# A change to a kernel

A Trainium2 kernel in raw Bass. Each change is traced through the code before it is run; then its result is given, and at the end why.

## The inputs

From the reference program:

~~~python
D_MODEL = 1024
BATCH = 1
SEQ = 1024
DEPTH = 1
HEAD_DIM = 64
NSA_HEADS = 8
NSA_KV_HEADS = 2
NSA_GROUP = NSA_HEADS // NSA_KV_HEADS
CMP_LEN = 32
CMP_STRIDE = 16
CMP_HIDDEN = 256
SEL_BLOCK = 64
SEL_TOPN = 16
NSA_WINDOW = 512
SEL_QBLK = 64
FORCE_SCORE = 1e4
DIL_PAIRS = ((128, 1), (512, 4), (2048, 16))
N_DIL_GROUPS = 3
DIL_HEADS_PER_GROUP = 4
DIL_HEADS = N_DIL_GROUPS * DIL_HEADS_PER_GROUP
QBLK = 128
NUM_BUCKETS = 32
REL_MAX_DIST = 2048
N_BIAS_HEADS = NSA_HEADS + DIL_HEADS
N_EXPERT_GROUPS = 4
EXPERTS_PER_GROUP = 8
N_EXPERTS = N_EXPERT_GROUPS * EXPERTS_PER_GROUP
TOPK_IN_GROUP = 2
D_EXPERT = 512
MOE_ROW_BLOCK = 256
RMS_EPS = 1e-6
NSA_Q_W = NSA_HEADS * HEAD_DIM
NSA_KV_W = 3 * 2 * NSA_KV_HEADS * HEAD_DIM
NSA_GATE_W = 3 * NSA_HEADS
DIL_QKV_W = 3 * DIL_HEADS * HEAD_DIM
MERGE_W = 2 * D_MODEL
IN_W = NSA_Q_W + NSA_KV_W + NSA_GATE_W + DIL_QKV_W + MERGE_W
NSA_OUT_W = NSA_HEADS * HEAD_DIM
DIL_OUT_W = DIL_HEADS_PER_GROUP * HEAD_DIM
def setup_inputs(seed: int = 0) -> dict:
    key = jax.random.key(seed)
    ks = jax.random.split(key, 24)
    def nrm(k, shape, s):
        return jax.random.normal(k, shape, jnp.float32) * s
    return {
        "x": nrm(ks[0], (BATCH, SEQ, D_MODEL), 1.0),
        "c": nrm(ks[1], (BATCH, D_MODEL), 1.0),
        "rel_bias": nrm(ks[2], (NUM_BUCKETS, N_BIAS_HEADS), 0.2),
        "ada_w": nrm(ks[3], (DEPTH, D_MODEL, 6 * D_MODEL), D_MODEL ** -0.5),
        "ada_b": nrm(ks[4], (DEPTH, 6 * D_MODEL), 0.01),
        "norm1": 1.0 + nrm(ks[5], (DEPTH, D_MODEL), 0.02),
        "norm2": 1.0 + nrm(ks[6], (DEPTH, D_MODEL), 0.02),
        "w_in": nrm(ks[7], (DEPTH, D_MODEL, IN_W), D_MODEL ** -0.5),
        "cmp_pos": nrm(ks[8], (DEPTH, 2, CMP_LEN, HEAD_DIM), 0.1),
        "cmp_w1": nrm(ks[9], (DEPTH, 2, CMP_LEN * HEAD_DIM, CMP_HIDDEN), (CMP_LEN * HEAD_DIM) ** -0.5),
        "cmp_w2": nrm(ks[10], (DEPTH, 2, CMP_HIDDEN, HEAD_DIM), CMP_HIDDEN ** -0.5),
        "w_up_nsa": nrm(ks[11], (DEPTH, NSA_OUT_W, D_MODEL), NSA_OUT_W ** -0.5),
        "w_up_dil": nrm(ks[12], (DEPTH, DIL_OUT_W, D_MODEL), DIL_OUT_W ** -0.5),
        "w_o": nrm(ks[13], (DEPTH, D_MODEL, D_MODEL), D_MODEL ** -0.5),
        "router_wg": nrm(ks[14], (DEPTH, D_MODEL, N_EXPERT_GROUPS), D_MODEL ** -0.5),
        "router_bg": nrm(ks[15], (DEPTH, N_EXPERT_GROUPS), 0.01),
        "router_we": nrm(ks[16], (DEPTH, D_MODEL, N_EXPERTS), D_MODEL ** -0.5),
        "router_be": nrm(ks[17], (DEPTH, N_EXPERTS), 0.01),
        "exp_w1": nrm(ks[18], (DEPTH, N_EXPERTS, D_MODEL, D_EXPERT), D_MODEL ** -0.5),
        "exp_w3": nrm(ks[19], (DEPTH, N_EXPERTS, D_MODEL, D_EXPERT), D_MODEL ** -0.5),
        "exp_w2": nrm(ks[20], (DEPTH, N_EXPERTS, D_EXPERT, D_MODEL), D_EXPERT ** -0.5),
        "norm_f": 1.0 + nrm(ks[21], (D_MODEL,), 0.02),
    }
def setup_inputs(seed=0):
    import zlib
    import numpy as np
    out = dict(_drawn_inputs(seed))
    spreads = {}
    factors = {'norm1': 2.962,
     'router_bg': 60.8,
     'router_be': 13.49,
     'norm_f': 7.519,
     'norm2': 2.945,
     'cmp_pos': 3.398}
    for name, (base, spread) in spreads.items():
        noise = np.random.default_rng([zlib.crc32(name.encode()), seed]).standard_normal(out[name].shape)
        drawn = base * np.exp(spread * noise) if base else spread * noise
        out[name] = __import__('jax').numpy.asarray(drawn.astype(out[name].dtype))
    for name, factor in factors.items():
        out[name] = (out[name] * factor).astype(out[name].dtype)
    return out
~~~

## The kernel

This version passes the check below. Parts that the changes do not touch are left out, as marked.

~~~python
from contextlib import ExitStack
import numpy as np
import concourse.bass as bass
from concourse import mybir
ALU = mybir.AluOpType
ACT = mybir.ActivationFunctionType
F32 = mybir.dt.float32
I32 = mybir.dt.int32
U32 = mybir.dt.uint32
AX = mybir.AxisListType.X
P = 128
BANK = 512
D = 1024
KD = D // P
S = 1024
NT = S // P
DH = 64
NSA_H, NSA_KV = 8, 2
DIL_G, DIL_H = 3, 4
# ... lines 20 to 23 left out
CMP_LEN, CMP_STRIDE, CMP_HID = 32, 16, 256
NC = (S - CMP_LEN) // CMP_STRIDE + 1
LP = CMP_LEN // 2
# ... lines 27 to 45 left out
R_Q, R_CK, R_CV, R_SK, R_WK, R_DQ = 0, 512, 640, 768, 896, 1024
# ... lines 47 to 104 left out
        self.sem, self.n = sem, 0
# ... lines 106 to 111 left out
class Core:
# ... lines 113 to 121 left out
        self.vecT = self.sbuf(ctx, "vecT", [P, 104])
# ... lines 123 to 133 left out
        self.d_v = dram("d_v", (DIL_G, S, DIL_H * DH))
# ... lines 135 to 138 left out
    def sbuf(self, ctx, name, shape, dt=F32):
        return ctx.enter_context(self.nc.sbuf_tensor("sb_" + name, shape, dt))
    def sem(self, name):
        sem = self.stage.enter_context(self.nc.semaphore(name))
        self.stage_sems.append(sem.num)
        return sem
# ... lines 145 to 148 left out
    def clear_semaphores(self, numbers):
        with self.nc.Block() as block:
            @block.gpsimd
            def _(pool):
                first = min(numbers)
                while first <= max(numbers):
                    last = first
# ... lines 156 to 165 left out
def stage_condition_and_norm(k, hT, room, oT, hold, vD, ahead):
    nc = k.nc
    with ExitStack() as mem:
# ... lines 169 to 226 left out
        def _(act):
# ... lines 228 to 250 left out
            for t in range(3):
                if t == 2:
                    act.wait_ge(s_vecT, 1)
                    act.activation(k.cond[:, :], k.vecT[:, 0:8], ACT.Silu).then_inc(s_cond, 1)
# ... lines 255 to 272 left out
        def _(dve):
            dve.wait_ge(s_vecps, 1)
            dve.tensor_copy(k.vecT[:, :], k.psum[:, 0, 0:104]).then_inc(s_vecT, 1)
# ... lines 276 to 396 left out
RG = 3 * NSA_H // 2
RV = 2 * P + RG
# ... lines 399 to 418 left out
def stage_projections(k, hT, vS, vD, gates, room, kc, vc, spare, ahead, g2row):
    nc = k.nc
    with ExitStack() as mem:
# ... lines 422 to 427 left out
        w1c = room[:, 0:2 * LP * CMP_HID].rearrange("p (a l n) -> p a l n", a=2, l=LP)
        w2c = room[:, 2 * LP * CMP_HID:].rearrange("p (a c d) -> p a c d", a=2, c=2)
# ... lines 430 to 438 left out
        vflat = vD[:, :, :, :, :].rearrange("p g t h d -> p (g t h d)")
        tok = [vflat[:, i * half_k:(i + 1) * half_k].rearrange("p (k t) -> p k t", k=KD // 2) for i in range(3)] + [
            spare[:, 4:6, :].rearrange("p a t -> p (a t)").rearrange("p (k t) -> p k t", k=KD // 2)]
        quarter = lambda a, b: hT[:, a * KD // 2:(a + 1) * KD // 2, b * BANK:(b + 1) * BANK]
        stage = [ahead.b_sel[1][x][:, :].rearrange("p (a b) -> p a b", a=2) for x in range(2)]
        wva = ahead.b_win_all[:, 0:KD * RV].rearrange("p (k c) -> p k c", k=KD)
        wvy = sb("wvy", [P, KD, RV])
        wvd = sb("wvd", [P, 2, KD, 256])
        graw = ahead.graw
        kT2 = spare[:, 0:4, :].rearrange("p (a h) t -> p a h t", a=2)
        blk = ahead.keys_all[:, 0:2 * LP * NSA_KV * NC].rearrange("p (a l c) -> p a l c", a=2, l=LP)
        act1 = ahead.gelu
        s_store = [k.sem(f"b_store{i}") for i in range(2)]
        s_tab, s_ones, s_cw = k.s_tables, k.sem("b_ones"), k.sem("b_cmp_weights")
        s_wv = [k.sem(f"b_wv{i}") for i in range(2)]
# ... lines 454 to 460 stand in the diff
            "zero", "blocks", "hidden", "gelu", "out_ps", "out", "tables"))
        s_gates = k.sem("b_gates")
        w_in = k.w_in[0].rearrange("(k p) n -> p k n", p=P)
        pairs = [(col + 2 * P * i, col + 2 * P * i + gap, row + 2 * P * i, scale)
                 for col, gap, row, n, scale in RUNS for i in range(n)]
        npairs = len(pairs)
        CMP_PAIR = [p[2] for p in pairs].index(R_CK)
        M1, M2, M6, M5, M7, M3, M4 = range(7)
        done = lambda g, i: 7 * g + i + 1
        bank = lambda g, i: (7 * g + i) % 8
        C11, U2, U5, C22, U3, C12, C21 = range(7)
        used = lambda g, i: 7 * g + i + 1
        last_use = {M6: U2, M5: U5, M7: U3, M2: C11, M3: C12, M4: C21}
        HT, HK = NT // 2, KD // 2
# ... lines 475 to 490 stand in the diff
        vbank = lambda v, i: 4 + (7 * v + i + 2) % 4
        vdone = lambda v, i: 7 * v + i + 1
        vused = lambda v, i: 7 * v + i + 1
        def stores_of(c, v):
            return sum(1 for w in range(v + 1) if set_of(w, c) > 0)
        block = k.block(mem)
        @block.sync
        def _(sp):
            for g, (col, col2, row, scale) in enumerate(pairs):
                if g == 0:
                    continue
                if g >= 2:
# ... lines 503 to 508 stand in the diff
                for c in (C11, C22, C12, C21):
# ... lines 510 to 516 stand in the diff
                    for br, row in ((0, R_SK), (1, R_WK)):
                        for x in range(2):
                            sp.dma_start(ahead.keys[DH * x:DH * (x + 1), br, :, :],
# ... lines 520 to 535 stand in the diff
            tables = spread_bias(pool, k, s_tab)
            pool.memset(vS[:, :, :, DH:DH + 1], 1.0).then_inc(s_ones, 1)
            pool.memset(kc[:, :, :], 0.0).then_inc(s_zero, 1)
            pool.memset(vc[:, :, :], 0.0).then_inc(s_zero, 1)
            pool.wait_ge(s_zero, 2)
            pool.memset(vc[0:NC, :, DH:DH + 1], 1.0).then_inc(s_zero, 1)
            for kv in range(2):
                pool.wait_ge(s_store[kv], 16 * (CMP_PAIR + 1))
                src = k.d_qk[R_CK + P * kv:R_CK + P * (kv + 1), :].rearrange("(h d) t -> d h t", d=DH)
                pool.dma_start(kT2[0:DH, kv], src).then_inc(s_kT, 16)
                pool.dma_start(kT2[DH:P, kv, :, 0:S - 1], src[:, :, 1:S]).then_inc(s_kT, 16)
            pool.wait_ge(s_kT, 64)
            for kv in range(2):
                for lp in range(LP):
                    src = kT2[:, kv, :, 2 * lp:2 * lp + CMP_STRIDE * (NC - 1) + 1:CMP_STRIDE]
# ... lines 551 to 559 stand in the diff
        def _(act):
            for g, (col, col2, row, scale) in enumerate(pairs):
                act.wait_ge(s_done, done(g, M1))
                if g >= 1:
                    act.wait_ge(s_used, used(g - 1, U2))
                act.activation(m1, k.psum[:, bank(g, M1), :], ACT.Copy, scale=scale).then_inc(s_m1, 1)
                if g == CMP_PAIR:
                    c0 = C_DIL + 2 * DILW
                    for dst, lo, hi in ((wva[:, :, 0:P], C_SELV, C_SELV + P), (wva[:, :, P:RV], C_WINV, C_GATE + RG),
                                        (wvy[:, :, 0:256], c0, c0 + 256), (wvy[:, :, 256:RV], C_GATE + RG, C_DIL)):
                        act.dma_start(dst, w_in[:, :, lo:hi]).then_inc(s_wv[0], 16)
                    for n in range(2):
                        act.dma_start(wvd[:, n], w_in[:, :, c0 + 256 * (n + 1):c0 + 256 * (n + 2)]).then_inc(s_wv[1], 16)
                act.wait_ge(s_used, used(g, C12))
                act.dma_start(k.d_qk[row:row + P, :], stage[0].rearrange("p a b -> p (a b)")).then_inc(s_store[0], 16)
# ... lines 575 to 584 stand in the diff
                if v >= 1:
                    act.wait_ge(s_vused, vused(v - 1, U2))
                act.copy(vm1[:, 0:n], k.psum[:, vbank(v, M1), 0:n]).then_inc(s_vm1, 1)
                if v == SPLIT:
                    for kv in range(2):
                        for hc in range(2):
                            act.wait_ge(s_hid, 2 * kv + hc + 1)
                            act.activation(act1[:, kv, hc, :], k.psum[:, 2 * kv + hc, 0:NSA_KV * NC], ACT.Gelu_apprx_tanh
                                           ).then_inc(s_gelu, 1)
# ... lines 594 to 599 stand in the diff
                dve.wait_ge(s_w[g % 2], 32 * (g // 2 + 1))
                if g >= 2:
                    dve.wait_ge(s_done, done(g - 2, M3))
                a11, a12, a21, a22 = (wq[g % 2][s][:, 4 * h:4 * h + 4, :] for s in range(2) for h in range(2))
                s1, s2, s3, s4 = (sums[:, g % 2, i] for i in range(4))
                dve.tensor_tensor(s1, a21, a22, ALU.add).then_inc(s_sums, 1)
                dve.wait_ge(s_sums, 4 * g + 1)
                dve.tensor_tensor(s2, s1, a11, ALU.subtract).then_inc(s_sums, 1)
                dve.tensor_tensor(s3, a11, a21, ALU.subtract).then_inc(s_sums, 1)
                dve.wait_ge(s_sums, 4 * g + 2)
                dve.tensor_tensor(s4, a12, s2, ALU.subtract).then_inc(s_sums, 1)
            weight_sums(0)
            dve.tensor_tensor(tok[0], quarter(0, 1), quarter(0, 0), ALU.subtract).then_inc(s_tok, 1)
            dve.wait_ge(s_tok, 1)
            dve.tensor_tensor(tok[1], quarter(1, 1), tok[0], ALU.subtract).then_inc(s_tok, 1)
            dve.tensor_tensor(tok[2], quarter(1, 1), quarter(0, 1), ALU.subtract).then_inc(s_tok, 1)
            dve.wait_ge(s_tok, 2)
            dve.tensor_tensor(tok[3], quarter(1, 0), tok[1], ALU.subtract).then_inc(s_tok, 1)
            for g, (col, col2, row, scale) in enumerate(pairs):
                add = lambda dst, i, src: dve.scalar_tensor_tensor(dst, k.psum[:, bank(g, i), :], scale, src,
                                                                   ALU.mult, ALU.add).then_inc(s_used, 1)
                def store(x, b, i, src):
                    dst, split = rows_out(x, b, row)
                    dve.scalar_tensor_tensor(dst, split(k.psum[:, bank(g, i), :]), scale, split(src), ALU.mult, ALU.add
                                             ).then_inc(s_used, 1)
                dve.wait_ge(s_m1, g + 1)
                dve.wait_ge(s_done, done(g, M2))
# ... lines 627 to 629 left out
                dve.wait_ge(s_done, done(g, M6))
                if g >= 1:
                    dve.wait_ge(s_used, used(g - 1, C21))
                add(u2, M6, m1)
                dve.wait_ge(s_used, used(g, U2))
                dve.wait_ge(s_done, done(g, M5))
                add(u5, M5, u2)
                dve.wait_ge(s_used, used(g, U5))
                dve.wait_ge(s_done, done(g, M7))
                if g >= 1:
                    dve.wait_ge(s_store[1], 16 * g)
                store(1, 1, M7, u5)
                add(u3, M7, u2)
                if g + 1 < npairs:
                    weight_sums(g + 1)
                dve.wait_ge(s_done, done(g, M3))
                store(0, 1, M3, u5)
                dve.wait_ge(s_used, used(g, U3))
                dve.wait_ge(s_done, done(g, M4))
                store(1, 0, M4, u3)
            def v_sums(grp):
                a11, a12, a21, a22 = (x[grp][:, HK * h:HK * (h + 1)] for x in (vx, vy) for h in range(2))
                dve.wait_ge(s_wv[grp], (64, 32)[grp])
                sem = s_vsums[grp]
                dve.tensor_tensor(s1s[grp], a21, a22, ALU.add).then_inc(sem, 1)
# ... lines 655 to 662 stand in the diff
                grp, t = divmod(v, HT)
                n = width[grp]
                ps = lambda i: k.psum[:, vbank(v, i), 0:n]
                heads = lambda a: a[:, 0:256].rearrange("p (h d) -> p h d", d=DH)
                def add(dst, i, src):
                    dve.tensor_tensor(dst, ps(i), src, ALU.add).then_inc(s_vused, 1)
                def put(c, i, src):
                    tile = t + out_tile[c]
                    if grp == 0:
                        cols = slice(RG, 2 * RG) if c in (C21, C22) else slice(0, RG)
                        dve.tensor_tensor(graw[:, tile, cols], ps(i)[:, 256:RV], src[:, 256:RV], ALU.add)
                    if set_of(v, c) == 0:
                        dve.tensor_tensor(vS[:, tile, :, 0:DH], heads(ps(i)), heads(src), ALU.add).then_inc(s_vused, 1)
# ... lines 676 to 685 stand in the diff
                    dve.wait_ge(s_vused, vused(v - 1, C21))
                add(u2_, M6, m1_)
                dve.wait_ge(s_vused, vused(v, U2))
                dve.wait_ge(s_v, vdone(v, M5))
                add(u5_, M5, u2_)
                dve.wait_ge(s_vused, vused(v, U5))
                dve.wait_ge(s_v, vdone(v, M7))
                put(C22, M7, u5_)
                add(u3_, M7, u2_)
                if v == 1:
                    for x in range(2):
                        dve.wait_ge(s_store[x], 16 * npairs)
                    v_sums(1)
                if v == HT:
                    dve.wait_ge(s_zero, 3)
                    dve.wait_ge(s_o, 1)
                    for x in range(2):
                        dve.tensor_copy(kc[DH * x:DH * (x + 1), x, :], k.psum[0:DH, 0, 0:NSA_KV * NC]).then_inc(s_out, 1)
# ... lines 704 to 707 left out
                dve.wait_ge(s_v, vdone(v, M3))
                put(C12, M3, u5_)
                dve.wait_ge(s_vused, vused(v, U3))
                dve.wait_ge(s_v, vdone(v, M4))
                put(C21, M4, u3_)
        @block.tensor
        def _(pe):
            def product(g, i, w, x):
                n = 7 * g + i
                if n >= 8:
                    was, j = divmod(n - 8, 7)
                    pe.wait_ge(s_m1 if j == M1 else s_used, was + 1 if j == M1 else used(was, last_use[j]))
                for kk in range(KD // 2):
                    mm = pe.matmul(k.psum[:, bank(g, i), :], w[:, kk, :], x[:, kk, :], start=(kk == 0), stop=(kk == KD // 2 - 1))
                mm.then_inc(s_done, 1)
            for g in range(npairs):
                a11, a12, a21, a22 = (wq[g % 2][s][:, 4 * h:4 * h + 4, :] for s in range(2) for h in range(2))
# ... lines 725 to 737 left out
            def v_product(v, i, x, w):
                grp, t = divmod(v, HT)
                n = 7 * v + i
                if n == 0:
                    pe.wait_ge(s_used, used(npairs - 2, C21))
                if n == 1:
                    pe.wait_ge(s_m1, npairs)
                if n == 2:
                    pe.wait_ge(s_used, used(npairs - 1, C21))
                if n >= 4:
                    was, j = divmod(n - 4, 7)
                    pe.wait_ge(s_vm1 if j == M1 else s_vused, was + 1 if j == M1 else vused(was, last_use[j]))
                for kk in range(HK):
                    mm = pe.matmul(k.psum[:, vbank(v, i), 0:width[grp]], x[:, kk, t * P:(t + 1) * P], w[:, kk, :],
                                   start=(kk == 0), stop=(kk == HK - 1))
                mm.then_inc(s_v, 1)
            def compressed_hidden():
                pe.wait_ge(s_cw, 64)
                for kv in range(2):
                    pe.wait_ge(s_blk, LP * (kv + 1))
# ... lines 758 to 763 left out
            def compressed_out():
                pe.wait_ge(s_gelu, 2)
                for hc in range(2):
                    mm = pe.matmul(k.psum[0:DH, 0, 0:NSA_KV * NC], w2c[:, 0, hc, :], act1[:, 0, hc, :],
# ... lines 768 to 770 left out
                for h in range(NSA_KV):
                    for hc in range(2):
                        mm = pe.matmul(k.psum[0:NC, 2, h * DH:(h + 1) * DH], act1[:, 1, hc, h * NC:(h + 1) * NC],
                                       w2c[:, 1, hc, :], start=(hc == 0), stop=(hc == 1))
                mm.then_inc(s_o, 1)
            for v in range(NV):
                grp = v // HT
                a11, a12, a21, a22 = (x[grp][:, HK * h:HK * (h + 1)] for x in (vx, vy) for h in range(2))
                if v % HT == 0:
                    pe.wait_ge(s_wv[grp], (64, 32)[grp])
                v_product(v, M1, quarter(0, 0), a11)
                v_product(v, M2, quarter(1, 0), a12)
                if v % HT == 0:
                    pe.wait_ge(s_vsums[grp], 2)
# ... lines 785 to 792 stand in the diff
                    compressed_hidden()
                if v == HT:
                    compressed_out()
            idle_products(pe, k, 3, 1)
class Ahead:
    def __init__(self, k, ctx, hold):
        self.keys_all = hold.all[:, 0:2 * NSA_KV * S]
        self.keys = self.keys_all.rearrange("p (b h t) -> p b h t", b=2, h=NSA_KV)
        self.b_sel = [[k.sbuf(ctx, f"n_b_sel{i}{x}", [P, S]) for x in range(2)] for i in range(2)]
# ... lines 802 to 807 left out
        self.last = hold.rest[:, 1024 + NT * 3 * NSA_H:]
        self.wq = [self.b_sel[0][x][:, :].rearrange("p (k c) -> p k c", k=KD) for x in range(2)]
# ... lines 810 to 813 left out
    def load_bias(self, eng, k, i):
        for x in range(2):
            h = 2 * i + x
            eng.dma_start(self.b_sel[i % 2][x][:, :], k.d_sel[h]).then_inc(self.s_b[i % 2], 16)
            eng.dma_start(self.b_win[i % 2][x], k.d_win[h]).then_inc(self.s_b[i % 2], 16)
            eng.dma_start(self.b_cmp[i % 2][x][:, 0:119], k.d_cmp[h][:, 0:119]).then_inc(self.s_b[i % 2], 16)
TURNED = 8
AHEAD = 3
class Turns:
    def __init__(self, steps, banks):
        self.banks = banks
        self.chunks, self.engine, self.count = [], [], []
        done = {0: 0, 1: 0}
        for jobs in steps:
            tiles = [(x, n, j) for x in range(2) for n, width in enumerate(jobs) for j in range(width)]
            mine = []
            for first in range(0, len(tiles), 4):
# ... lines 831 to 833 left out
                done[e] += 1
                self.count.append(done[e])
            self.chunks.append(mine)
    def last(self, s):
        return self.chunks[s][-1][0] + 1
    def step_of(self, c):
# ... lines 840 to 846 stand in the diff
        k.stage = mem
        sb = lambda n, s, d=F32: k.sbuf(mem, "d_" + n, s, d)
        PAIRS = NSA_H // 2
        keys, b_sel, b_win, b_cmp = ahead.keys, ahead.b_sel, ahead.b_win, ahead.b_cmp
        s_keys, s_q, s_b = ahead.s_keys, ahead.s_q, ahead.s_b
        probs = [[sb(f"probs{i}{x}", [P, S]) for x in range(2)] for i in range(3)]
        rest = q[:, PAIRS:PAIRS + 2, :].rearrange("p a b -> p (a b)")
        pcmp = [[rest[:, (2 * i + x) * P:(2 * i + x + 1) * P] for x in range(2)] for i in range(2)]
        nmax = sb("nmax", [P, 16])
        parts = [rest[:, 512 + 6 * DH * i:512 + 6 * DH * (i + 1)].rearrange("p (x g d) -> p x g d", x=2, g=3)
# ... lines 857 to 863 stand in the diff
        s_copied = (s_cact, s_cdve)
        CMP, SEL, WIN = 0, 1, 2
        order = lambda i: range(NT) if i % 2 == 0 else reversed(range(NT))
# ... lines 867 to 874 left out
        before = [sum(2 * len(kinds) for _, _, kinds in steps[:s]) for s in range(NS + 1)]
# ... lines 876 to 879 left out
        def bias(s, n, x):
# ... lines 881 to 883 left out
            if kinds[n] == SEL:
                return b_sel[i % 2][x][:, S - width(t, SEL):S]
            return b_win[i % 2][x][:, WIN_TILES * P - width(t, WIN):WIN_TILES * P]
# ... lines 887 to 896 stand in the diff
            sp.dma_start(first_bias(k), k.d_dtab[0, 0:2].rearrange("h p w -> p h w")).then_inc(k.s_set0, 16)
        @block.tensor
        def _(pe):
            pe.wait_ge(s_keys, 64)
            for s in range(NS + 2):
                if s < NS:
# ... lines 903 to 908 left out
                    for n, kind in enumerate(kinds):
# ... lines 910 to 952 left out
        def _(act):
            def copy(c, part):
# ... lines 955 to 958 left out
                act.copy(turned[c % TURNED][:, 0:n], k.psum[:, 4 + c % 3, 0:n]).then_inc(s_cact, 1)
            for s in range(NS + 1):
                mine = turns.of(s - 1, 0) if s >= 1 else []
                if s < NS:
                    i, t, kinds = steps[s]
                    for x in range(2):
                        for n, kind in enumerate(kinds):
# ... lines 966 to 970 left out
                            act.activation(p, p, ACT.Exp, scale=-1.0, bias=nmax[:, no % 16:no % 16 + 1]
                                           ).then_inc(s_probs, 1)
                for c, part in mine:
                    copy(c, part)
# ... lines 975 to 980 stand in the diff
                    u = v // 2
                    i, t, _ = steps[v]
                    den, inv, coef = (small[:, u % 2, n, :] for n in range(3))
# ... lines 984 to 989 left out
                    gate = gates[:, t, :].rearrange("p (g h) -> p h g", g=3)[:, 2 * i:2 * i + 2, :]
# ... lines 991 to 997 left out
                if s < NS:
# ... lines 999 to 1001 left out
                    for x in range(2):
                        for n, kind in enumerate(kinds):
                            no, w, off = soft_no(s, n, x), width(t, kind), offset(t, kind)
                            dve.wait_ge(s_scores, score_no(s, len(kinds) - 1, x))
                            if s >= 3:
                                dve.wait_ge(s_turned, turns.last(s - 3))
                            settle(dve, s_passed)
                            src = k.psum[:, 2 * x:2 * x + 2, :].rearrange("p a b -> p (a b)")[:, off:off + w]
                            dve.tensor_tensor_reduce(tile(s, n, x)[:, 0:w], src, bias(s, n, x), -1.0, FLOOR, ALU.add,
                                                     ALU.min, nmax[:, no % 16:no % 16 + 1]).then_inc(s_biased, 1)
                for c, part in (turns.of(s - 1, 1) if 1 <= s <= NS else []):
# ... lines 1013 to 1016 left out
                    dve.tensor_copy(turned[c % TURNED][:, 0:n], k.psum[:, 4 + c % 3, 0:n]).then_inc(s_cdve, 1)
        @block.gpsimd
        def _(pool):
# ... lines 1020 to 1025 stand in the diff
                pool.tensor_tensor(psums[u % 2][:, :, :], parts[u % 2][:, :, 0, :], parts[u % 2][:, :, 1, :], ALU.add
                                   ).then_inc(s_added, 1)
                pool.wait_ge(s_added, 2 * u + 1)
                pool.tensor_tensor(o_nsa[:, t, 2 * DH * i:2 * DH * (i + 1)].rearrange("p (x d) -> p x d", x=2),
                                   psums[u % 2][:, :, :], parts[u % 2][:, :, 2, :], ALU.add).then_inc(s_added, 1)
def first_bias(k):
    return k.front[:, AHEAD * 4 * D - 4 * P:].rearrange("p (x w) -> p x w", x=2)
def stage_dilated(k, vD, spare, turned, hold):
    nc = k.nc
    with ExitStack() as mem:
        k.stage = mem
        sb = lambda n, s, d=F32: k.sbuf(mem, "e_" + n, s, d)
        SETS = DIL_G * DIL_H // 2
# ... lines 1039 to 1048 left out
        (s_passed, s_scores, s_biased, s_probs, s_turned, s_cact, s_cdve, s_summed, s_staged, s_store) = (
            k.sem("e_" + n) for n in ("passed", "scores", "biased", "probs", "turned", "copied_act", "copied_dve",
# ... lines 1051 to 1107 left out
        def _(pe):
            for s in range(NS + 2):
                if s < NS:
# ... lines 1111 to 1113 left out
                    if s == 0:
                        pe.wait_ge(k.s_vd, 16 * DIL_G * NT)
# ... lines 1116 to 1154 left out
        def _(act):
            def copy(c, part):
# ... lines 1157 to 1160 left out
                act.copy(turned[c % TURNED][:, 0:w], k.psum[:, 4 + c % 2, 0:w]).then_inc(s_cact, 1)
# ... lines 1162 to 1176 left out
        def _(dve):
            for s in range(NS + 3):
# ... lines 1179 to 1185 left out
                if s < NS:
# ... lines 1187 to 1189 left out
                    for x in range(2):
                        for m in range(2):
                            w = ntiles(s, m) * P
                            dve.wait_ge(s_scores, 4 * s + 2 + x + 1)
                            if s >= 3:
                                dve.wait_ge(s_turned, turns.last(s - 3))
# ... lines 1196 to 1200 left out
                for c, part in (turns.of(s - 1, 1) if 1 <= s <= NS else []):
# ... lines 1202 to 1205 left out
                    dve.tensor_copy(turned[c % TURNED][:, 0:w], k.psum[:, 4 + c % 2, 0:w]).then_inc(s_cdve, 1)
# ... lines 1207 to 1227 left out
def stage_merge(k, hT, oT, o_nsa, room, mT, g1row, g2row, w_o, hold, s_wo):
    nc = k.nc
    with ExitStack() as mem:
        k.stage = mem
        sb = lambda n, s, d=F32: k.sbuf(mem, "g_" + n, s, d)
        HB, HK = BANK // 2, KD // 2
# ... lines 1234 to 1241 left out
        tok = [w_o[:, 2 * i:2 * i + 2, :].rearrange("p a b -> p (a b)").rearrange("p (k t) -> p k t", k=HK) for i in range(4)]
# ... lines 1243 to 1248 left out
        s_dl, s_v, s_ew, s_sum, s_tr, s_eva = (k.sem("g_" + n) for n in (
# ... lines 1250 to 1252 left out
        s_tok, s_sums, s_done, s_used, s_m1, s_sig, s_up, s_mul, s_merged = (k.sem("g_" + n) for n in (
# ... lines 1254 to 1259 left out
        M1, M2, M6, M5, M7, M4, M3 = range(7)
        done = lambda c, i: 7 * c + i + 1
        C11, U2, U5, C22, U3, C21, C12 = range(7)
        used = lambda c, i: 7 * c + i + 1
# ... lines 1264 to 1296 left out
        def _(dve):
            v = Count(s_v)
            nm = lambda g: dl[:, g, :, :, DH + 1]
            def first_sums(c):
# ... lines 1301 to 1303 left out
                a11, a21, a22 = hold.wm[c % 2][:, 0, 0:HK], hold.wm[c % 2][:, 1, 0:HK], hold.wm[c % 2][:, 1, HK:]
# ... lines 1305 to 1376 left out
            for c in range(KD + 1):
                todo = list(units[c])
                gates = c < KD
# ... lines 1380 to 1460 left out
        def _(pe):
            def turn(ns):
                for n in ns:
# ... lines 1464 to 1468 left out
                    for q in range(4):
                        t = 4 * tg + q
                        src = o_nsa[:, t, c * P:(c + 1) * P] if c < 4 else \
# ... lines 1472 to 1536 left out
NWIDE, NBIG, CAPB, CAPS = 7, 13, P, P // 2
# ... lines 1538 to 1541 left out
RING = 10
# ... lines 1543 to 1555 left out
def stage_out(k, mT, g1row, w_o, x2, chosen, s_wo, room):
    nc = k.nc
    with ExitStack() as mem:
# ... lines 1559 to 1563 left out
        HK, NPAIR = KD // 2, NT // 2
# ... lines 1565 to 1573 left out
        M1, M2, M6, M5, M7, M4, M3 = range(7)
        done = lambda u, i: 7 * u + i + 1
        C11, U2, U5, C22, U3, C21, C12 = range(7)
        used = lambda u, i: 7 * u + i + 1
# ... lines 1578 to 1585 left out
        last = room[:, (NT + 4) * BANK:(NT + 8) * BANK].rearrange("p (g h t) -> p g h t", g=2, h=2)[:, :, 1, :]
# ... lines 1587 to 1617 left out
        s_done, s_used, s_m1, s_sums, s_wide = (k.sem("h_" + n) for n in (
# ... lines 1619 to 1622 left out
        (s_v, s_hot, s_rank, s_dv, s_exp, s_hotr, s_be_ps, s_be) = (k.sem("h_" + n) for n in (
            "dve", "onehots", "rank_ps", "dexp", "exp", "rank_onehots", "blocks_ps", "blocks"))
# ... lines 1625 to 1654 left out
        def _(pe):
# ... lines 1656 to 1664 left out
            ones, tri = k.const[:, K_ONE:K_ONE + P], k.const[:, K_TRI:K_TRI + P]
# ... lines 1666 to 1693 left out
            for u in range(NPAIR):
                a11, a12, a21, a22 = quarters(u)
# ... lines 1696 to 1758 left out
        def _(dve):
# ... lines 1760 to 1762 left out
            def residual(u, i, j, t, half, other):
# ... lines 1764 to 1769 left out
                ps = k.psum[:, bank(u, i), :]
# ... lines 1771 to 1779 left out
            def row_sums(u):
                a11, a12, a21, a22 = quarters(u)
# ... lines 1782 to 1784 left out
            def row_sum3(u):
                a11, a12, a21, a22 = quarters(u)
                dve.wait_ge(s_sums, 4 * u + 2)
                tt(a21, a11, a21, ALU.subtract).then_inc(s_sums, 1)
            def row_sum4(u):
                a11, a12, a21, a22 = quarters(u)
# ... lines 1791 to 1793 left out
            def turned(t):
# ... lines 1795 to 1929 left out
        def _(act):
            def turned(t):
# ... lines 1932 to 2007 left out
def stage_moe(k, rows, chosen, g2row):
    nc = k.nc
    with ExitStack() as mem:
# ... lines 2011 to 2050 left out
        dest, quot, unit, row = (scratch(2, NT) for _ in range(4))
# ... lines 2052 to 2060 left out
        (s_v, s_table0, s_idx0, s_nover, s_start, s_diag, s_perexp, s_rowhot, s_onehots, s_slots, s_idx, s_be, s_nf) = (k.sem("m_" + n) for n in (
            "dve", "first_table", "first_slots", "overs", "over_starts", "expert_diag", "expert_rows", "row_onehots", "slot_onehots", "slots_ps", "slots", "blocks", "norm_f"))
# ... lines 2063 to 2076 left out
        s_passed = k.sem("m_pool_passed")
# ... lines 2078 to 2100 left out
        def _(sp):
            for b in range(1, NE):
                e = sp.value_load(be_i[0:1, order[b]:order[b] + 1], min_val=0, max_val=NE - 1)
                for i, w in enumerate((k.exp_w1, k.exp_w3, k.exp_w2)):
# ... lines 2105 to 2108 left out
                    if n >= RING:
                        last, part = divmod(n - RING, 3)
# ... lines 2111 to 2218 left out
        def _(act):
            def modulate(dst, w, done, some=range(KD)):
                for kk in some:
                    src = (k.psum[:, 2 + kk // 4, (kk % 4) * P:(kk % 4) * P + w] if w > CAPS else
                           k.psum[:, 2, (kk % 4) * P + CAPS * (kk // 4):(kk % 4) * P + CAPS * (kk // 4 + 1)])
                    last = act.activation(dst[:, kk, 0:w], src, ACT.Identity, scale=k.rowmod[:, 0, kk:kk + 1],
# ... lines 2225 to 2266 left out
        def _(dve):
# ... lines 2268 to 2308 left out
            v.inc(ts(unit, unit, ROUND, None, ALU.subtract)); v.wait(dve)
# ... lines 2310 to 2425 left out
        def _(pe):
# ... lines 2427 to 2445 left out
            def turn(src, w, done):
# ... lines 2447 to 2450 left out
                tr.then_inc(done, 1)
# ... lines 2452 to 2527 left out
def build(nc, args):
    with ExitStack() as ctx:
        k = Core(nc, ctx, args)
        s_wo = k.sem("w_o")
        k.s_router, k.s_set0, k.s_dil = k.sem("router"), k.sem("first_set"), k.sem("dilated_stored")
# ... lines 2533 to 2538 stand in the diff
        k.wr = k.sbuf(ctx, "wr", [P, KD, NG + NE])
        k.rb = k.sbuf(ctx, "rb", [P, NG + NE])
        k.front = k.sbuf(ctx, "front", [P, AHEAD * 4 * D])
        g2row = k.sbuf(ctx, "g2row", [P, D])
        with ExitStack() as mix:
            oT = k.front[:, 0:6 * S].rearrange("p (a b) -> p a b", a=6)
            hold = Hold(k, mix)
            room = k.sbuf(mix, "room", [P, 2 * LP * CMP_HID + 4 * DH])
            o_nsa = room[:, 0:NT * NSA_H * DH].rearrange("p (t c) -> p t c", t=NT)
            turned = [room[:, (NT + i) * BANK:(NT + i + 1) * BANK] for i in range(TURNED)]
            with ExitStack() as kv:
                vD = k.sbuf(kv, "vD", [P, DIL_G, NT, DIL_H, DH + 1])
                with ExitStack() as nsa:
                    vS = k.sbuf(nsa, "vS", [P, NT, 4, DH + 1])
                    gates = k.sbuf(nsa, "gates", [P, NT, 3 * NSA_H])
                    kc = k.sbuf(nsa, "kc", [P, 2, NSA_KV * NC])
                    vc = k.sbuf(nsa, "vc", [P, NSA_KV, DH + 1])
                    ahead = Ahead(k, nsa, hold)
# ... lines 2557 to 2563 stand in the diff
            w_o = k.sbuf(mix, "w_o_sb", [P, KD, D])
            stage_merge(k, rows, oT, o_nsa, room, mT, g1row, g2row, w_o, hold, s_wo)
            stage_out(k, mT, g1row, w_o, rows, chosen, s_wo, room)
# ... lines 2567 to 2584 left out
~~~

## The check

Each version is built for the chip and then run in the instruction-level simulator with its race detector on. The run must end, and the outputs must be finite and agree with the reference within bounds. A version can fail by a data race, a semaphore race, a deadlock, NaN or inf, wrong values, a read of memory that it has not written, or a refusal by the build. The simulator fills memory that was never written with NaN and refuses most reads of bytes that still belong to an earlier tile. The race detector takes semaphore waits and drains, with what follows from them, as order. Queue order serves between TensorE's matmuls and transposes, except in the row-tile case below; on another engine it does not order a compute instruction's write after an earlier compute instruction's read, whatever the distance. It also counts as data races, when nothing orders them, two engines on one PSUM bank and 32-partition quadrant, reads included; two matmuls from different row tiles of one tiling mode into one bank and quadrant; and two Pool instructions in which different Q7 cores both read or both write the same 16 partitions, the cores being counted from each operand's start partition. A wait on an engine's compute instruction covers its earlier compute instructions. Most reads of SBUF or PSUM bytes last written under another tensor's name are refused, padding included.

## Change 1, to the kernel above

~~~diff
--- before.py
+++ after.py
@@ -454,7 +454,7 @@
         s_tok, s_sums, s_done = (k.sem("b_" + n) for n in ("token_sums", "weight_sums", "products"))
         s_vsums = [k.sem(f"b_v_weight_sums{i}") for i in range(2)]
         s_v, s_vm1, s_vused = (k.sem("b_v_" + n) for n in ("products", "m1_out", "products_used"))
-        s_vst = [k.sem(f"b_v_store{i}") for i in range(4)]
+        s_vst = k.s_vst
         s_m1, s_used = k.sem("b_m1_out"), k.sem("b_products_used")
         s_kT = k.s_kT
         s_zero, s_blk, s_hid, s_gelu, s_o, s_out, s_table = (k.sem("b_cmp_" + n) for n in (
@@ -475,16 +475,19 @@
         NV = 2 * HT
         SPLIT = HT - 1
         flat = spare[:, 0:4, :].rearrange("p a t -> p (a t)")
+        wvy_flat = wvy[:, :, :].rearrange("p k c -> p (k c)")
         three = lambda at, n: [at[:, HK * n * i:HK * n * (i + 1)].rearrange("p (k c) -> p k c", k=HK) for i in range(3)]
         vx, vy = [wva, wvd[:, 0]], [wvy, wvd[:, 1]]
         width = [RV, 256]
         s1s, s2s, s4s = zip(three(flat, RV), [stage[0].rearrange("p a (k c) -> p (a k) c", k=2),
                                               stage[1].rearrange("p a (k c) -> p (a k) c", k=2),
-                                              ahead.b_sel[0][0][:, :].rearrange("p (k c) -> p k c", k=HK)])
+                                              wvy_flat[:, 0:HK * 256].rearrange("p (k c) -> p k c", k=HK)])
         vm1, vu2, vu5 = (g2row[:, RV * i:RV * (i + 1)] for i in range(3))
         vu3 = ahead.last[:, 0:RV]
-        staged = [ahead.b_sel[0][1][:, 256 * i:256 * (i + 1)] for i in range(4)]
         SLOT = {C11: 0, C12: 1, C21: 2, C22: 3}
+        def staged(c, v):
+            room_of = ahead.b_sel[0][1] if v < HT else wvy_flat[:, HK * 256:]
+            return room_of[:, 256 * SLOT[c]:256 * (SLOT[c] + 1)]
         out_tile = {C11: 0, C12: HT, C21: 0, C22: HT}
         def set_of(v, c):
             return 2 * (v // HT) + (c in (C21, C22))
@@ -503,6 +506,11 @@
                     sp.wait_ge(s_done, done(g - 2, M4))
                 for s, c in enumerate((col, col2)):
                     sp.dma_start(wq[g % 2][s], w_in[:, :, c:c + P]).then_inc(s_w[g % 2], 16)
+            sp.wait_ge(s_done, done(npairs - 1, M4))
+            sp.wait_ge(s_used, used(npairs - 1, C21))
+            for kv in range(2):
+                sp.dma_start(w1c[:, kv], k.cmp_w1[0, kv].rearrange("(l p) n -> p l n", p=P)).then_inc(s_cw, 16)
+                sp.dma_start(w2c[:, kv], k.cmp_w2[0, kv].rearrange("(c p) n -> p c n", p=P)).then_inc(s_cw, 16)
             for s in range(2):
                 sp.wait_ge(s_store[s], 16 * npairs)
             for v in range(NV):
@@ -510,7 +518,7 @@
                     if set_of(v, c) > 0:
                         t = v % HT + out_tile[c]
                         sp.wait_ge(s_vused, vused(v, c))
-                        sp.dma_start(k.d_v[set_of(v, c) - 1, t * P:(t + 1) * P, :], staged[SLOT[c]]
+                        sp.dma_start(k.d_v[set_of(v, c) - 1, t * P:(t + 1) * P, :], staged(c, v)
                                      ).then_inc(s_vst[SLOT[c]], 16)
                 if v == HT:
                     sp.wait_ge(s_hid, 4)
@@ -520,16 +528,10 @@
                                          k.d_qk[row:row + P, :].rearrange("(h d) t -> d h t", d=DH)).then_inc(ahead.s_keys, 16)
                     for i in range(NSA_H // 2):
                         sp.dma_start(spare[:, i, :], k.d_qk[R_Q + P * i:R_Q + P * (i + 1), :]).then_inc(ahead.s_q[i], 16)
-            for c in (C11, C12, C21, C22):
-                sp.wait_ge(s_vst[SLOT[c]], 16 * stores_of(c, NV - 1))
-            sp.wait_ge(s_table, 1)
-            ahead.load_bias(sp, k, 0)
-            v0, v1, v2 = (k.d_v[g].rearrange("s (h d) -> s h d", d=DH) for g in range(DIL_G))
-            for t in range(NT):
-                r, b = divmod(t, 2)
-                sp.dma_start(vD[:, 0, t, :, 0:DH], v0[t * P:(t + 1) * P]).then_inc(k.s_vd, 16)
-                sp.dma_start(vD[:, 1, t, :, 0:DH], v1[512 * b + r:512 * b + r + 509:4]).then_inc(k.s_vd, 16)
-                sp.dma_start(vD[:, 2, t, :, 0:DH], v2[t:t + 8 * (P - 1) + 1:8]).then_inc(k.s_vd, 16)
+                    for c in (C21, C22):
+                        sp.wait_ge(s_vst[SLOT[c]], 16 * stores_of(c, HT - 1))
+                    sp.wait_ge(s_table, 1)
+                    ahead.load_bias(sp, k, 0)
             sp.wait_ge(s_out, 3)
         @block.gpsimd
         def _(pool):
@@ -551,9 +553,7 @@
                     dst = blk[:, kv, lp, :].rearrange("p (h c) -> p h c", h=NSA_KV)
                     col = 72 + LP * kv + lp
                     pool.tensor_scalar(dst, src, k.vecT[:, col:col + 1], None, ALU.add).then_inc(s_blk, 1)
-            pool.wait_ge(s_v, vdone(NV - 1, M4))
-            pool.memset(vD[:, :, :, :, DH:DH + 1], 1.0).then_inc(s_ones, 1)
-            pool.wait_ge(s_ones, 2)
+            pool.wait_ge(s_ones, 1)
             pool.wait_ge(s_tab, tables)
             pool.sem_inc(s_table, 1)
         @block.scalar
@@ -575,10 +575,6 @@
                 act.wait_ge(s_used, used(g, C21))
                 act.dma_start(k.d_qk[row + P:row + 2 * P, :], stage[1].rearrange("p a b -> p (a b)")
                               ).then_inc(s_store[1], 16)
-            act.wait_ge(s_done, done(npairs - 1, M4))
-            for kv in range(2):
-                act.dma_start(w1c[:, kv], k.cmp_w1[0, kv].rearrange("(l p) n -> p l n", p=P)).then_inc(s_cw, 16)
-                act.dma_start(w2c[:, kv], k.cmp_w2[0, kv].rearrange("(c p) n -> p c n", p=P)).then_inc(s_cw, 16)
             for v in range(NV):
                 n = width[v // HT]
                 act.wait_ge(s_v, vdone(v, M1))
@@ -594,6 +590,7 @@
                 if v == HT:
                     act.wait_ge(s_vused, vused(HT - 1, C21))
                     act.activation(gates[:, :, :], graw[:, :, :], ACT.Sigmoid).then_inc(s_gates, 1)
+            act.activation(ahead.last[:, RV:RV + 1], k.vecT[:, 0:1], ACT.Exp).then_inc(s_gates, 1)
         @block.vector
         def _(dve):
             def weight_sums(g):
@@ -655,8 +652,9 @@
                 dve.wait_ge(sem, 1)
                 dve.tensor_tensor(s2s[grp], s1s[grp], a11, ALU.subtract).then_inc(sem, 1)
                 dve.tensor_tensor(a21, a11, a21, ALU.subtract).then_inc(sem, 1)
-                dve.wait_ge(sem, 2)
-                dve.tensor_tensor(s4s[grp], a12, s2s[grp], ALU.subtract).then_inc(sem, 1)
+                if grp == 0:
+                    dve.wait_ge(sem, 2)
+                    dve.tensor_tensor(s4s[0], a12, s2s[0], ALU.subtract).then_inc(sem, 1)
             dve.wait_ge(s_blk, 2 * LP)
             v_sums(0)
             for v in range(NV):
@@ -676,10 +674,13 @@
                         return
                     if stores_of(c, v) >= 2:
                         dve.wait_ge(s_vst[SLOT[c]], 16 * (stores_of(c, v) - 1))
-                    dve.tensor_tensor(staged[SLOT[c]], ps(i)[:, 0:256], src[:, 0:256], ALU.add).then_inc(s_vused, 1)
+                    dve.tensor_tensor(staged(c, v), ps(i)[:, 0:256], src[:, 0:256], ALU.add).then_inc(s_vused, 1)
                 m1_, u2_, u5_, u3_ = (a[:, 0:n] for a in (vm1, vu2, vu5, vu3))
                 dve.wait_ge(s_vm1, v + 1)
                 dve.wait_ge(s_v, vdone(v, M2))
+                if v == HT:
+                    dve.wait_ge(s_vsums[1], 2)
+                    dve.tensor_tensor(s4s[1], vx[1][:, HK:KD], s2s[1], ALU.subtract).then_inc(s_vsums[1], 1)
                 put(C11, M2, m1_)
                 dve.wait_ge(s_v, vdone(v, M6))
                 if v >= 1:
@@ -785,8 +786,10 @@
                 v_product(v, M6, tok[1], s2s[grp])
                 v_product(v, M5, tok[0], s1s[grp])
                 if v % HT == 0:
+                    pe.wait_ge(s_vsums[grp], 3)
+                v_product(v, M7, tok[2], a21)
+                if v % HT == 0:
                     pe.wait_ge(s_vsums[grp], 4)
-                v_product(v, M7, tok[2], a21)
                 v_product(v, M3, quarter(1, 1), s4s[grp])
                 v_product(v, M4, tok[3], a22)
                 if v == SPLIT:
@@ -840,7 +843,7 @@
         return next(s for s, mine in enumerate(self.chunks) if mine[-1][0] >= c)
     def of(self, s, engine):
         return [(c, part) for c, part in self.chunks[s] if self.engine[c] == engine]
-def stage_nsa(k, vS, gates, kc, vc, o_nsa, q, ahead, turned):
+def stage_nsa(k, vS, vD, gates, kc, vc, o_nsa, q, ahead, turned):
     assert S // 64 <= 16
     nc = k.nc
     with ExitStack() as mem:
@@ -857,7 +860,7 @@
                  for i in range(2)]
         psums = [rest[:, 1280 + 2 * DH * i:1280 + 2 * DH * (i + 1)].rearrange("p (x d) -> p x d", x=2) for i in range(2)]
         small = sb("small", [P, 2, 3, 6])
-        s_passed, s_clear = (k.sem("d_" + n) for n in ("passed", "cleared"))
+        s_passed, s_clear, s_ones = (k.sem("d_" + n) for n in ("passed", "cleared", "ones"))
         (s_scores, s_biased, s_probs, s_turned, s_cact, s_cdve, s_summed, s_small, s_scaled, s_added, s_fin) = (
             k.sem("d_" + n) for n in ("scores", "biased", "probs", "turned", "copied_act", "copied_dve", "summed",
                                       "small", "scaled", "added", "finished"))
@@ -887,10 +890,21 @@
         block = k.block(mem)
         @block.sync
         def _(sp):
+            def load_values(sp):
+                for x, stores in enumerate((NT // 2, NT // 2, NT, NT)):
+                    sp.wait_ge(k.s_vst[x], 16 * stores)
+                v0, v1, v2 = (k.d_v[g].rearrange("s (h d) -> s h d", d=DH) for g in range(DIL_G))
+                for t in range(NT):
+                    r, b = divmod(t, 2)
+                    sp.dma_start(vD[:, 0, t, :, 0:DH], v0[t * P:(t + 1) * P]).then_inc(k.s_vd, 16)
+                    sp.dma_start(vD[:, 1, t, :, 0:DH], v1[512 * b + r:512 * b + r + 509:4]).then_inc(k.s_vd, 16)
+                    sp.dma_start(vD[:, 2, t, :, 0:DH], v2[t:t + 8 * (P - 1) + 1:8]).then_inc(k.s_vd, 16)
             for i in range(1, PAIRS):
                 if i >= 2:
                     sp.wait_ge(s_biased, before[2 * NT * (i - 1)])
                 ahead.load_bias(sp, k, i)
+                if i == 1:
+                    load_values(sp)
             sp.wait_ge(s_biased, before[2 * NT * (PAIRS - 1)])
             sp.dma_start(q[:, 0, :], k.d_qk[R_DQ:R_DQ + P, :]).then_inc(k.s_set0, 16)
             sp.dma_start(q[:, 2, :], k.d_qk[R_DK:R_DK + P, :]).then_inc(k.s_set0, 16)
@@ -975,6 +989,7 @@
         @block.vector
         def _(dve):
             dve.wait_ge(s_clear, 4)
+            dve.wait_ge(s_ones, 1)
             for s in range(NS + 3):
                 v = s - 3
                 if 0 <= v and v % 2 == 1:
@@ -1020,6 +1035,7 @@
             for i in range(2):
                 for x in range(2):
                     pool.memset(pcmp[i][x][:, :], 0.0).then_inc(s_clear, 1)
+            pool.memset(vD[:, :, :, :, DH:DH + 1], 1.0).then_inc(s_ones, 1)
             for u in range(PAIRS * NT):
                 i, t, _ = steps[2 * u]
                 pool.wait_ge(s_fin, u + 1)
@@ -2533,6 +2549,7 @@
         k.s_first = [k.sem(f"first_expert{i}") for i in range(AHEAD)]
         k.s_kT, k.s_brow_out, k.s_tables = k.sem("cmp_rows"), k.sem("bias_rows"), k.sem("bias_tables")
         k.s_vd = k.sem("dilated_values")
+        k.s_vst = [k.sem(f"values_stored{i}") for i in range(4)]
         k.stage_sems.clear()
         rows = k.sbuf(ctx, "rows", [P, KD, S])
         chosen = Chosen(k, ctx, rows)
@@ -2557,7 +2574,7 @@
                     k.stage_sems.clear()
                     stage_condition_and_norm(k, rows, room, oT, hold, vD, ahead)
                     stage_projections(k, rows, vS, vD, gates, room, kc, vc, oT, ahead, g2row)
-                    stage_nsa(k, vS, gates, kc, vc, o_nsa, oT, ahead, turned)
+                    stage_nsa(k, vS, vD, gates, kc, vc, o_nsa, oT, ahead, turned)
                 stage_dilated(k, vD, oT, turned, hold)
             mT = k.sbuf(mix, "mT", [P, KD, S])
             g1row = k.sbuf(mix, "g1row", [P, D])
~~~

### Trace

1. The diff, hunk by hunk.
- `s_vst` becomes `k.s_vst`, four semaphores made in `build`.
- `s4s[1]` moves from `b_sel[0][0]` to columns 0:1024 of `wvy`. `staged` becomes a function: `b_sel[0][1]` for v<HT, `wvy` from column 1024 afterwards.
- The `w1c`/`w2c` loads move from act to sp.
- The store source becomes `staged(c, v)`.
- `load_bias(sp, k, 0)` moves into `v == HT`. The final `s_vst` waits and the vD loads leave the stage.
- Pool drops its M4 wait and the vD memset, and waits `s_ones` 1.
- Act gains an Exp into `ahead.last[:, RV:RV+1]`.
- `v_sums(1)` loses s4, which runs at v == HT.
- PE waits `s_vsums` 3 before M7 and 4 before M3.
- `stage_nsa` takes vD, memsets its ones (`s_ones`), and sp runs `load_values`.

2. Shapes. HK=4, RV=256+12=268, so `wvy` has 8*268=2144 columns. `s4s[1]` takes 4*256=1024 and staged takes 1024..2048. Both fit, and they do not overlap each other.

3. Is `wvy` free when reused? `vy[0]` is `wvy`, read by PE through v=3 as a21 and a22. DVE writes `s4s[1]` after `dve.wait_ge(s_v, vdone(v, M2))` with v=4, value 7*4+2=30. PE's M4 of v=3 is count 28, and matmuls complete in program order, so those reads are over. The DVE reads in `v_sums(0)` reach PE through `s_vsums[0]` and return through `s_v`. The first staged write in `wvy`, `put(C11, ...)` at v=4, follows the same wait.

4. Can the late s4 block the pipeline? At v=4 PE issues M1 and M2, needing only `s_wv[1]` and used counts of v=3. DVE then waits `s_vsums[1]` 2, already supplied by `v_sums(1)` at v=1, and s4 takes it from 3 to 4. PE needs 2 for M6, 3 for M7 and 4 for M3. No cycle. For group 0 the third increment is a21, the operand M7 reads, so splitting the wait keeps each operand covered.

5. Store counts. `set_of` is 0 for C11 and C12 in v<4, so slots 0 and 1 store in v=4..7 (64 each), and slots 2 and 3 in v=0..7 (128 each). `load_values` waits 16*4, 16*4, 16*8, 16*8: equal. At v == HT sp waits 64 on slots 2 and 3 after issuing their fifth store. Could the fifth fill that count? DVE waited 16*(5-1)=64 before writing the fifth staged tile, and sp issued the store after that write's `s_vused`. The fourth store was therefore complete, and the wait has one meaning.

6. Early `load_bias(0)`. `b_sel[0]` held wq, finished by `done(npairs-1, M4)`, and staged data for v<4, finished by the 64 waits. `b_win` shares storage with `wva` by its name; group 0 is finished once v=4's stores have been released. `s_table` still follows `s_tab`. The layout of `b_cmp` beside `gelu` is on left-out lines and is not held against the change.

7. `w1c` loads: sp waits the last product and `used(npairs-1, C21)`; four DMAs give the 64 that PE awaits in `s_cw`. The Exp reads `vecT`, which an earlier stage wrote, and its column 268 lies just beyond vu3's 0:268. `hold.rest`'s width is left out.

8. vD. The ones go to column DH from Pool, and the DMAs write 0:DH, so they are disjoint. The tokens in vD belong to the previous block. The first dilated reads wait `k.s_vd` 16*3*8=384, and DVE in `stage_nsa` waits `s_ones`. The vD side closes.

9. The removed block also carried the waits for all stores. What now waits for the stores of v=7 in `stage_projections`? DVE's `16 * (stores_of(c, v) - 1)` reaches only v=6. After the loop sp has only `sp.wait_ge(s_out, 3)`, which concerns the compressed keys and values. Four DMAs reading `wvy` columns 1024..2048 may thus be in flight when the stage ends. The Trainium skill's DMA page says DMAs finish independently of the issuing queue and only the full semaphore count shows completion; here an engine barrier does not end these four SP stores.

10. Do those bytes have a new owner? `wvy = sb("wvy", ...)` is stage-local, unlike the old `b_sel[0][1]`, which lived in Ahead. `stage_nsa` allocates `probs` as six [P, 1024] tiles, then 16+36 columns: 6196 in all. The printed stage-local tiles of projections are `wvy` 2144 and `wvd` 4096, 6240 in all. The sums and remaining wq buffer are declared on left-out lines. That `w1c` in `room` must wait for the last product suggests working tiles live in `room` rather than here. If `wvy` opens the stage's space, staged columns 1024..2048 are exactly `probs[0][1]`.

11. Is the first probs write ordered after the stores? DVE's first `tensor_tensor_reduce` waits `s_clear`, `s_ones`, `s_scores` and bias arrival. PE waits `s_keys` and `s_q`. The keys and queries were issued by sp at v=4, before the v=7 stores, so their completion says nothing of those stores. Only sp waits `k.s_vst`, inside `load_values` after `load_bias(1)`; its increments go to `k.s_vd`, first awaited in `stage_dilated`. No printed wait joins the stores to DVE. `k.block`'s body is left out; nothing printed shows that it waits for these semaphores.

12. Weighing. Counts, PE order and vD loading close. What stays open is the DMA read of staged `wvy` for v=7 against DVE's write of `probs` on the same addresses in the next stage. A detector working from order would report it whatever the timing. The exact offset of `wvy` rests on left-out lines, which leaves some chance of a pass. The forecast is a data race.

Verdict before the run: it fails with a data race (chance of passing: 30 in 100).

### Result

The version failed with a data race.

~~~text
RaceCondition: Single-core race (core 0)
WRITE(sb_d_probs01) without proper synchronization with prior op READ(sb_b_wvy) that updates values_stored0 to 64, but this WRITE only waited on values_stored0 >= 48. The prior op is SDMA packets on HWDGE queue of SP (qSPDynamicHW) engines 0,1,2,3,4,5,6,7,8,9,10,11,12,13,14,15 (#71 on engine 0).
Prior Instruction I-543 :  SP DMACopy wait:S[b_v_products_used]>=50 out=[dt.float32@d_v_set+360448:[[256, 128], [1, 256]]] in=[dt.float32@sb_b_wvy_set+1024:[[2144, 128], [1, 256]]] queue=qSPDynamicHW mode=Copy oob_is_err=True cce_op=AluOpType.bypass single_packet=False ant_dge_precooked=True  update:S[values_stored0]+=16
Current Instruction I-5443 : DVE TENSOR_TENSOR_REDUCE_ADD_MIN out=[dt.float32@sb_d_probs01_set:[[1024, 128], [1, 128]], dt.float32@sb_d_nmax_set+2:[[16, 128], [1, 1]]] in=[dt.float32@psum_set+1024:[[4096, 128], [1, 128]], dt.float32@sb_n_b_sel01_set+896:[[1024, 128], [1, 128]], 100000000000000000000, -1] isa_opcode=174 verify=True op_name=TENSOR_TENSOR_REDUCE_ADD_MIN rd1_en=True subdim=0 shape=CustomDveShape.TTSS imm2=0.0 row=1 perf_max=0 stateful=False 
~~~

## Trying a fix

Steps 9 to 11 found it: I-543 waits for 50 = 7*7+1, so it is v=7's C11 store reading `wvy`; DVE knows 48 of 64 when I-5443 writes `probs01`. DVE needs all four final `k.s_vst` counts; waiting there keeps stores and value loads across the stage boundary.

~~~diff
--- before.py
+++ after.py
@@ -991,4 +991,6 @@
             dve.wait_ge(s_clear, 4)
             dve.wait_ge(s_ones, 1)
+            for x, stores in enumerate((NT // 2, NT // 2, NT, NT)):
+                dve.wait_ge(k.s_vst[x], 16 * stores)
             for s in range(NS + 3):
                 v = s - 3
~~~

The waits for 64, 64, 128 and 128 precede every DVE write of `probs`; the ACT exponentials follow through `s_biased`. The counts are the final totals, so no later increment can fill them, and the stores depend on nothing in `stage_nsa`, so no cycle arises. The remaining risk is a later fault hidden behind this one, perhaps around the moved vD loads or left-out allocations; a pass is likely. Chance of passing: 85 in 100.

The patched version passed the check.

The run confirms that four waits at the head of DVE's loop close the race in the simulator; the patched version was not run on a chip. It cures the fault. DVE's loop now starts only after the last stores. A wait just before the first `probs[0][1]` write might be enough, but the exact offset of `wvy` and the body of `tile` are on left-out lines. The forecast's "ACT exponentials follow through `s_biased`" rests on left-out lines.

## Why change 1 failed

A write over bytes that a DMA reads has to be ordered after that read. The rule is in the message; the Trainium skill's DMA page adds that only the full increment proves completion. Before the change, SP's closing `16 * stores_of(c, NV - 1)` waits drained every store before the stage ended. On a chip the DMA could send overwritten values to `d_v`: a real unordered hazard, though its timing was not run.

The trace in hindsight. Steps 9 to 11 decided it. Step 10 rested on left-out allocations when it supposed that "`wvy` opens the stage's space"; the message shows that I-543's and I-5443's bytes overlap, but not the exact offset of `wvy`. Step 6's reading of `b_win` "by its name", and the `hold.rest` width in step 7, also rested on left-out lines. The message reports nothing on either, and the patched version passed with those lines unchanged.

To carry over. When a change removes a stage's closing DMA waits and moves the store source into a stage-local tile, find who next owns those bytes and check that every write to them is ordered, by its own wait or through other waits, after the completion of the stores that read them. A throttle of one store fewer does not cover the last store.
